# A change to a kernel

A Trainium2 kernel in Tile for eight cores. Each change is traced through the code before it is run; then its result is given, and at the end why.

## The reference

~~~python
import math
import jax, jax.numpy as jnp
from jax import lax
import numpy as np
D_MODEL = 2048
BATCH = 1
SEQ = 256
DEPTH = 1
DIFF_HEADS = 8
DIFF_HEAD_DIM = 64
DIFF_V_DIM = 2 * DIFF_HEAD_DIM
DIFF_WIDTH = DIFF_HEADS * DIFF_V_DIM
SWA_Q_HEADS = 16
SWA_KV_HEADS = 4
SWA_GROUP = SWA_Q_HEADS // SWA_KV_HEADS
SWA_HEAD_DIM = 64
SWA_WIDTH = SWA_Q_HEADS * SWA_HEAD_DIM
SWA_KV_WIDTH = SWA_KV_HEADS * SWA_HEAD_DIM
WINDOW = 128
Q_BLOCK = 128
D_FF = 5504
NORM_EPS = 1e-6
N_BRANCHES = 2
NEG_INF = -1e30
COL_SIZES = (DIFF_WIDTH, DIFF_WIDTH, DIFF_WIDTH, SWA_WIDTH, SWA_KV_WIDTH, SWA_KV_WIDTH, N_BRANCHES * D_MODEL)
IN_COLS = DIFF_WIDTH * 3 + SWA_WIDTH + 2 * SWA_KV_WIDTH + N_BRANCHES * D_MODEL
kernel_name = "hybrid_diffattn_swa_sink_gated_macaron"
def rmsnorm(x, g):
    xf = x.astype(jnp.float32)
    y = xf * lax.rsqrt(jnp.mean(xf * xf, axis=-1, keepdims=True) + NORM_EPS)
    return (y * g.astype(jnp.float32)).astype(x.dtype)
def alibi_slopes(n):
    return jnp.asarray(2.0 ** (-8.0 * np.arange(1, n + 1) / n), dtype=jnp.float32)
def swiglu(h, w_in, w_out):
    gu = h @ w_in
    g, u = jnp.split(gu, 2, axis=-1)
    return (jax.nn.silu(g) * u) @ w_out
def diff_attention(q, k, v, lam_params, subln, lam_init):
    B, S = q.shape[0], q.shape[1]
    nb = S // Q_BLOCK
    scale = DIFF_HEAD_DIM ** -0.5
    q = q.reshape(B, S, DIFF_HEADS, 2, DIFF_HEAD_DIM) * scale
    k = k.reshape(B, S, DIFF_HEADS, 2, DIFF_HEAD_DIM)
    v = v.reshape(B, S, DIFF_HEADS, DIFF_V_DIM)
    lp = lam_params.astype(jnp.float32)
    lam = jnp.exp(jnp.sum(lp[0] * lp[1])) - jnp.exp(jnp.sum(lp[2] * lp[3])) + lam_init
    slopes = alibi_slopes(DIFF_HEADS)
    k_pos = jnp.arange(S, dtype=jnp.int32)
    qb = jnp.moveaxis(q.reshape(B, nb, Q_BLOCK, DIFF_HEADS, 2, DIFF_HEAD_DIM), 1, 0)
    def body(args):
        qi, i = args
        s = jnp.einsum('bqhcd,bkhcd->bhcqk', qi, k).astype(jnp.float32)
        q_pos = i * Q_BLOCK + jnp.arange(Q_BLOCK, dtype=jnp.int32)
        dist_i = q_pos[:, None] - k_pos[None, :]
        dist = dist_i.astype(jnp.float32)
        bias = -slopes[:, None, None, None] * dist
        s = jnp.where(dist_i >= 0, s + bias, NEG_INF)
        p = jax.nn.softmax(s, axis=-1)
        a = p[:, :, 0] - lam * p[:, :, 1]
        return jnp.einsum('bhqk,bkhe->bqhe', a.astype(v.dtype), v)
    o = lax.map(body, (qb, jnp.arange(nb, dtype=jnp.int32)))
    o = jnp.moveaxis(o, 0, 1).reshape(B, S, DIFF_HEADS, DIFF_V_DIM)
    o = rmsnorm(o, subln) * (1.0 - lam_init)
    return o.reshape(B, S, DIFF_WIDTH)
def swa_attention(q, k, v, sinks):
    B, S = q.shape[0], q.shape[1]
    nb = S // Q_BLOCK
    scale = SWA_HEAD_DIM ** -0.5
    qb = (q * scale).reshape(B, nb, Q_BLOCK, SWA_KV_HEADS, SWA_GROUP, SWA_HEAD_DIM)
    kb = k.reshape(B, nb, Q_BLOCK, SWA_KV_HEADS, SWA_HEAD_DIM)
    vb = v.reshape(B, nb, Q_BLOCK, SWA_KV_HEADS, SWA_HEAD_DIM)
    pad = ((0, 0), (1, 0), (0, 0), (0, 0), (0, 0))
    kk = jnp.concatenate([jnp.pad(kb, pad)[:, :-1], kb], axis=2)
    vv = jnp.concatenate([jnp.pad(vb, pad)[:, :-1], vb], axis=2)
    s = jnp.einsum('bnqkgd,bnskd->bnkgqs', qb, kk).astype(jnp.float32)
    blk = jnp.arange(nb, dtype=jnp.int32)[:, None]
    q_pos = blk * Q_BLOCK + jnp.arange(Q_BLOCK, dtype=jnp.int32)[None, :]
    k_pos = blk * Q_BLOCK - Q_BLOCK + jnp.arange(2 * Q_BLOCK, dtype=jnp.int32)[None, :]
    dist_i = q_pos[:, :, None] - k_pos[:, None, :]
    mask = (dist_i >= 0) & (dist_i < WINDOW) & (k_pos[:, None, :] >= 0)
    slopes = alibi_slopes(SWA_Q_HEADS).reshape(SWA_KV_HEADS, SWA_GROUP)
    bias = -slopes[None, :, :, None, None] * dist_i.astype(jnp.float32)[:, None, None]
    s = jnp.where(mask[None, :, None, None], s + bias[None], NEG_INF)
    sink = jnp.broadcast_to(sinks.astype(jnp.float32).reshape(1, 1, SWA_KV_HEADS, SWA_GROUP, 1, 1),
                            s.shape[:-1] + (1,))
    p = jax.nn.softmax(jnp.concatenate([s, sink], axis=-1), axis=-1)[..., :-1]
    o = jnp.einsum('bnkgqs,bnskd->bnqkgd', p.astype(vv.dtype), vv)
    return o.reshape(B, S, SWA_WIDTH)
def setup_float32(seed: int = 0) -> dict:
    key = jax.random.key(0)
    ks = jax.random.split(key, 20)
    f32 = jnp.float32
    def w(k, shape, fan_in):
        return jax.random.normal(k, shape, f32) * (fan_in ** -0.5)
    def gain(k, dim):
        return 1.0 + 0.02 * jax.random.normal(k, (DEPTH, dim), f32)
    return {
        "x": jax.random.normal(ks[0], (BATCH, SEQ, D_MODEL), f32),
        "ffn1_norm_pre": gain(ks[1], D_MODEL),
        "ffn1_w_in": w(ks[2], (DEPTH, D_MODEL, 2 * D_FF), D_MODEL),
        "ffn1_w_out": w(ks[3], (DEPTH, D_FF, D_MODEL), D_FF),
        "ffn1_norm_post": gain(ks[4], D_MODEL),
        "mix_norm_pre": gain(ks[5], D_MODEL),
        "w_in": w(ks[6], (DEPTH, D_MODEL, IN_COLS), D_MODEL),
        "diff_lambda": 0.1 * jax.random.normal(ks[7], (DEPTH, 4, DIFF_HEAD_DIM), f32),
        "diff_subln": gain(ks[8], DIFF_V_DIM),
        "swa_sinks": 0.5 * jax.random.normal(ks[9], (DEPTH, SWA_Q_HEADS), f32),
        "w_branch_diff": w(ks[10], (DEPTH, DIFF_WIDTH, D_MODEL), DIFF_WIDTH),
        "w_branch_swa": w(ks[11], (DEPTH, SWA_WIDTH, D_MODEL), SWA_WIDTH),
        "w_out": w(ks[12], (DEPTH, D_MODEL, D_MODEL), D_MODEL),
        "mix_norm_post": gain(ks[13], D_MODEL),
        "ffn2_norm_pre": gain(ks[14], D_MODEL),
        "ffn2_w_in": w(ks[15], (DEPTH, D_MODEL, 2 * D_FF), D_MODEL),
        "ffn2_w_out": w(ks[16], (DEPTH, D_FF, D_MODEL), D_FF),
        "ffn2_norm_post": gain(ks[17], D_MODEL),
    }
def reference_float32(x, ffn1_norm_pre, ffn1_w_in, ffn1_w_out, ffn1_norm_post, mix_norm_pre, w_in,
              diff_lambda, diff_subln, swa_sinks, w_branch_diff, w_branch_swa, w_out,
              mix_norm_post, ffn2_norm_pre, ffn2_w_in, ffn2_w_out, ffn2_norm_post):
    split_idx = []
    acc = 0
    for c in COL_SIZES[:-1]:
        acc += c
        split_idx.append(acc)
    for l in range(DEPTH):
        lam_init = 0.8 - 0.6 * math.exp(-0.3 * l)
        h = rmsnorm(x, ffn1_norm_pre[l])
        x = x + 0.5 * rmsnorm(swiglu(h, ffn1_w_in[l], ffn1_w_out[l]), ffn1_norm_post[l])
        h = rmsnorm(x, mix_norm_pre[l])
        proj = h @ w_in[l]
        dq, dk, dv, sq, sk, sv, gates = jnp.split(proj, split_idx, axis=-1)
        B, S = x.shape[0], x.shape[1]
        sk = sk.reshape(B, S, SWA_KV_HEADS, SWA_HEAD_DIM)
        sv = sv.reshape(B, S, SWA_KV_HEADS, SWA_HEAD_DIM)
        ya = diff_attention(dq, dk, dv, diff_lambda[l], diff_subln[l], lam_init) @ w_branch_diff[l]
        yb = swa_attention(sq, sk, sv, swa_sinks[l]) @ w_branch_swa[l]
        ga, gb = jnp.split(gates, 2, axis=-1)
        y = (jax.nn.sigmoid(ga) * ya + jax.nn.sigmoid(gb) * yb) @ w_out[l]
        x = x + rmsnorm(y, mix_norm_post[l])
        h = rmsnorm(x, ffn2_norm_pre[l])
        x = x + 0.5 * rmsnorm(swiglu(h, ffn2_w_in[l], ffn2_w_out[l]), ffn2_norm_post[l])
    return x
_drawn_inputs = setup_float32
def setup_float32(seed=0):
    import zlib
    import numpy as np
    out = dict(_drawn_inputs(seed))
    spreads = {}
    factors = {'ffn1_norm_pre': 3.036,
     'ffn1_norm_post': 4.606,
     'diff_subln': 11.218,
     'swa_sinks': 17.708,
     'mix_norm_post': 10.917,
     'ffn2_norm_pre': 18.579,
     'ffn2_norm_post': 117.278}
    for name, (base, spread) in spreads.items():
        noise = np.random.default_rng([zlib.crc32(name.encode()), seed]).standard_normal(out[name].shape)
        drawn = base * np.exp(spread * noise) if base else spread * noise
        out[name] = __import__('jax').numpy.asarray(drawn.astype(out[name].dtype))
    for name, factor in factors.items():
        out[name] = (out[name] * factor).astype(out[name].dtype)
    return out
def setup_inputs():
    return {k: jnp.asarray(v).astype(jnp.bfloat16) for k, v in setup_float32(0).items()}
def reference(**inputs):
    out = reference_float32(**{k: v.astype(jnp.float32) for k, v in inputs.items()})
    return jax.tree.map(lambda v: v.astype(jnp.bfloat16), out)
~~~

## The kernel

This version passes the check below. Parts that the changes do not touch are left out, as marked.

~~~python
import math
import numpy as np
import concourse.bass as bass
from concourse import mybir
BF = mybir.dt.bfloat16
F32 = mybir.dt.float32
ACT = mybir.ActivationFunctionType
OP = mybir.AluOpType
AX = mybir.AxisListType
ET = mybir.EngineType
P = 128
NKT = 16
def pos(k):
    return (k % 2) * 8 + k // 2
DFF = 688
NJ = 6
EPS = 1e-6
ALL8 = ("core_a", "core_b", "hbm")
def input_shard_spec():
    return {
        "ffn1_w_out": (None, ALL8, None),
        "ffn2_w_out": (None, ALL8, None),
        "w_branch_diff": (None, None, ALL8),
        "w_branch_swa": (None, None, ALL8),
        "w_out": (None, ALL8, None),
        "swa_sinks": (None, ALL8),
    }
# ... lines 28 to 41 left out
def _consts_bf():
    import ml_dtypes
    c = np.zeros((P, 400), np.float32)
    c[:, 0:128] = np.eye(P)
    c[:, 128:256] = 1.0
    for p in range(P):
        c[p, 256 + p % 16] = 1.0
    e = np.zeros((P, 8, P), np.float32)
    for c_ in range(8):
        for p in range(P):
            e[p, c_, c_ * 16 + p % 16] = 1.0
    return np.concatenate([c[:, :272], e.reshape(P, 1024)], 1).astype(ml_dtypes.bfloat16)
def _own_sel():
    import ml_dtypes
    c = np.zeros((8, P, 16), np.float32)
    for r in range(8):
        for t in range(16):
            c[r, 16 * r + t, t] = 1.0
    return c.reshape(8 * P, 16).astype(ml_dtypes.bfloat16)
def kernel(tc, ins, outs):
    nc = tc.nc
    pid = nc.partition_id()
    out = outs[0]
    bias_d = nc.inline_tensor(_bias_table(), name="bias_tab")
# ... lines 66 to 74 left out
    ):
        def pa(dtype=F32):
            return ps.tile([P, 512 if dtype == F32 else 1024], dtype, tag="a", bufs=6, name="pa")
        def po(dtype=F32):
            return ps.tile([P, 512 if dtype == F32 else 1024], dtype, tag="o", bufs=2, name="po")
        loads = []
        def ld(out, in_, depth=None):
            d = nc.sync.dma_start(out=out, in_=in_)
            if depth is not None and len(loads) >= depth:
                tc.add_manual_dep(d.ins, loads[-depth].ins.name,
                                  mybir.DependencyInfo(mybir.DependencyClass.Sync, mybir.DependencyReason.DATA),
                                  reason="bounded load queue")
            loads.append(d)
        cbf = per.tile([P, 1296], BF, name="cbf")
        graw = per.tile([80, 128], BF, name="graw")
        xr = [per.tile([P, 2048], BF, name=f"xr{h}") for h in range(2)]
        W1 = [per.tile([P, 2, DFF], BF, name=f"w1_{k}") for k in range(NKT)]
        WR = per.tile([P, NKT, 2, 64], BF, name="wr")
        W2 = [per.tile([P, 2048], BF, name=f"w2_{j}") for j in range(NJ)]
        bias = per.tile([P, 3, 256], F32, name="bias")
        own = per.tile([P, 16], BF, name="own")
        subln = per.tile([P, 128], BF, name="subln")
        lamr = per.tile([P, 256], BF, name="lamr")
        snk = per.tile([P, 2], BF, name="snk")
        WM = [per.tile([P, 4, 1152], BF, name=f"wm{g}") for g in range(4)]
        WO = per.tile([P, 2, 2048], BF, name="wo")
        gains = per.tile([P, 96], F32, name="gains")
        gperm = per.tile([P, 96], F32, name="gperm")
        gpp = per.tile([P, 2, 16], F32, name="gpp")
        gfin = per.tile([P, 256], BF, name="gfin")
        XT = [per.tile([P, NKT, P], BF, name=f"xt{h}") for h in range(2)]
        RB = [per.tile([P, P], F32, name=f"rb{h}") for h in range(2)]
        RR0 = [per.tile([P, 1], F32, name=f"rr{h}") for h in range(2)]
        XRES = [per.tile([P, NKT, 16], F32, name=f"xres{h}") for h in range(2)]
        identf = per.tile([P, P], F32, name="identf")
        onesf = per.tile([P, P], F32, name="onesf")
        modf = per.tile([P, P], F32, name="modf")
        cst = per.tile([P, 4], F32, name="cst")
        KT = per.tile([P, 2, 2, P], BF, name="kt_all")
        QZ = [per.tile([P, 4, P], BF, name=f"qz{h}") for h in range(2)]
        VV = per.tile([P, 2, 192], BF, name="vv")
        GT = [per.tile([P, 4, P], F32, name=f"gt{h}") for h in range(2)]
        RCV = [per.tile([P, 2048], BF, name=f"rcv{h}") for h in range(2)]
        HB = [per.tile([P, 2048], BF, name=f"hb{h}") for h in range(2)]
        OBT = [per.tile([P, 2048], BF, name=f"ob{h}") for h in range(2)]
        RBX = [[per.tile([P, P], F32, name=f"rbx{s}{h}") for h in range(2)] for s in range(2)]
        OB = [t[:].rearrange("p (r f) -> p r f", r=8) for t in OBT]
        FB = HB
        YP = xr
        WB = [XT[i][:].rearrange("p k t -> p (k t)").rearrange("p (r c) -> p r c", r=8) for i in range(2)]
# ... lines 125 to 128 left out
        def warm(n):
            o = po()
            for _ in range(n):
                nc.tensor.matmul(o[:], wz[:, 0:P], wz, start=True, stop=True)
        nc.scalar.dma_start(out=graw[0:16, :], in_=ins["ffn1_norm_pre"][0, :].rearrange("(k d) -> k d", k=16))
        ld(cbf[:, 0:272], cbf_d[:, 0:272])
        for q in range(2):
            ld(xr[0][:, q * 1024:(q + 1) * 1024], x[0, 0:128, q * 1024:(q + 1) * 1024])
        for i, n in enumerate(["ffn1_norm_post", "mix_norm_pre", "mix_norm_post", "ffn2_norm_pre"]):
            nc.scalar.dma_start(out=graw[16 * i + 16:16 * i + 32, :], in_=ins[n][0, :].rearrange("(k d) -> k d", k=16))
        nc.scalar.preload_act_table_set("natural_log_exp_and_others")
        HT = [per.tile([P, NJ, P], BF, name=f"ht{h}") for h in range(2)]
# ... lines 141 to 144 left out
        for h in range(2):
            nc.gpsimd.memset(QZ[h][:].rearrange("p a t -> p (a t)"), 0.0)
        def load_w1(name, depth, mid=None):
            src = ins[name][0].rearrange("k (g c) -> k g c", g=2)
            for k in range(NKT):
                if depth is None:
                    ld(W1[k][:], src[k * P:(k + 1) * P, :, bass.ds(pid * DFF, DFF)])
                else:
                    for g in range(2):
                        ld(W1[k][:, g, :], src[k * P:(k + 1) * P, g, bass.ds(pid * DFF, DFF)], depth)
                if mid and k in mid:
                    mid[k]()
        def pack_rem(k):
            nc.gpsimd.tensor_copy(WR[:, k, :, 0:48], W1[k][:, :, 640:DFF])
        def load_w2(name, depth):
            w = 1024 if depth is None else 512
            for q in range(2048 // w):
                for j in range(NJ):
                    n = min(P, DFF - j * P)
                    cs = slice(q * w, q * w + w)
                    ld(W2[j][:n, cs], ins[name][0, j * P:j * P + n, cs], depth)
        def load_x1():
            ld(xr[1][:], x[0, 128:256, :])
            ld(own[:], own_d[bass.ds(pid * P, P), :])
        load_w1("ffn1_w_in", None, {1: load_x1})
        load_w2("ffn1_w_out", None)
        wi = ins["w_in"][0]
        half = pid // 2
        D, DG, DB = 4, 4, 5
        def load_qkv():
            for g in range(4):
                if g == 2:
                    ld(lamr[:], ins["diff_lambda"].rearrange("o a d -> o (a d)").broadcast_to([P, 256]))
                    ld(snk[:], ins["swa_sinks"][0:1, :].broadcast_to([P, 2]))
                    ld(subln[:], ins["diff_subln"][0:1, :].broadcast_to([P, 128]))
                rows = wi[g * 512:(g + 1) * 512, :].rearrange("(k p) c -> p k c", p=P)
                for k in range(4):
                    ld(WM[g][:, k, 0:512].rearrange("p (s c) -> p s c", s=4),
                       rows[:, k, 0:4096].rearrange("p (s c) -> p s c", s=4)[:, :, bass.ds(pid * 128, 128)], D)
                for s in range(2):
                    ld(WM[g][:, :, 512 + 64 * s:576 + 64 * s], rows[:, :, bass.ds(half * 64 + (4096 + 256 * s), 64)], D)
        def load_gates():
            for s in range(2):
                for g in range(4):
                    rows = wi[g * 512:(g + 1) * 512, :].rearrange("(k p) c -> p k c", p=P)
                    ld(WM[g][:, :, 640 + 256 * s:896 + 256 * s],
                       rows[:, :, bass.ds(pid * 256 + (4608 + 2048 * s), 256)], DG)
        def load_small():
            ld(bias[:].rearrange("p a b -> p (a b)"), bias_d[bass.ds(pid * P, P), :], D)
        def load_branch():
            for i, n in enumerate(["w_branch_diff", "w_branch_swa"]):
                for q in range(4):
                    ld(WB[i][:, 2 * q:2 * q + 2, :], ins[n][0, 256 * q:256 * q + 256, :].rearrange("(k p) c -> p k c", p=P), DB)
            for q in range(4):
                for j in range(2):
                    ld(WO[:, j, q * 512:(q + 1) * 512], ins["w_out"][0, j * P:(j + 1) * P, q * 512:(q + 1) * 512], DB)
        def load_late_small():
            ld(cbf[:, 272:1296], cbf_d[:, 272:1296], D)
            for c in range(8):
                ld(gfin[16 * c:16 * c + 16, :], ins["ffn2_norm_post"][0:1, 256 * c:256 * c + 256].broadcast_to([16, 256]), D)
        load_qkv()
        load_small()
        load_gates()
        GN = {n: i for i, n in enumerate(["pre1", "post1", "prem", "postm", "pre2"])}
        G1 = gains[:, 0:16]
        def gq(n):
            return gperm[:, 16 * GN[n]:16 * GN[n] + 16]
        for i, v in enumerate([EPS, math.log(0.5), math.log(0.8)]):
            nc.vector.memset(cst[:, i:i + 1], v)
        LB = {1.0: 0.0, 0.5: cst[:, 1:2], 0.8: cst[:, 2:3]}
        def rpow(dst, src, n, post):
            nc.scalar.activation(dst, src, ACT.Ln, bias=cst[:, 0:1], scale=1.0 / n)
            nc.scalar.activation(dst, dst, ACT.Exp, bias=LB[post], scale=-0.5)
        def sigm(dst, src):
            nc.vector.tensor_scalar(src, src, -43.0, None, OP.max)
            nc.scalar.activation(dst, src, ACT.Exp, scale=-1.0)
            nc.scalar.activation(dst, dst, ACT.Ln, bias=1.0)
            nc.scalar.activation(dst, dst, ACT.Exp, scale=-1.0)
# ... lines 223 to 226 left out
        def gains_rest():
            gp = po(BF)
            nc.tensor.transpose(gp[:, 0:80], graw[:], ident[0:80, 0:80])
            nc.vector.tensor_copy(gains[:, 16:80], gp[:, 16:80])
            nc.vector.tensor_copy(gperm[:, 0:80].rearrange("p (n j c) -> p n j c", n=5, j=2), gains[:, 0:80].rearrange("p (n c j) -> p n j c", n=5, j=2))
            nc.vector.tensor_tensor(gpp[:, 0, :], gq("post1"), gq("prem"), OP.mult)
            nc.vector.tensor_tensor(gpp[:, 1, :], gq("postm"), gq("pre2"), OP.mult)
        def stage0_t(h):
            for q in range(2):
                tp = po(BF)
                for k in range(8):
                    kk = q * 8 + k
                    nc.tensor.transpose(tp[:, k * P:(k + 1) * P], xr[h][:, kk * P:(kk + 1) * P], ident)
                for q2 in range(2):
                    ks = slice(q * 8 + q2 * 4, q * 8 + q2 * 4 + 4)
                    nc.vector.tensor_tensor(
                        XT[h][:, ks, :], tp[:, q2 * 512:(q2 + 1) * 512].rearrange("p (k t) -> p k t", k=4),
                        G1[:, ks].unsqueeze(2).broadcast_to([P, 4, P]), OP.mult)
        def stage0_ss(h):
            ss = wk.tile([P, 1], F32, name="ss0")
            nc.scalar.activation(WO[:, h, :], xr[h][:], ACT.Square, accum_out=ss[:])
            rpow(RR0[h][:], ss[:], 2048, 1.0)
            return ss
        def stage0_s(h):
            dg = wk.tile([P, P], F32, bufs=1, name="dg")
            nc.vector.tensor_scalar(dg[:], identf[:], RR0[h][:], None, OP.mult)
            rp = po()
            nc.tensor.matmul(rp[:, 0:128], onesf[:], dg[:], start=True, stop=True)
            nc.scalar.copy(RB[h][:], rp[:, 0:128])
            op_ = po()
            for k in range(NKT):
                nc.tensor.matmul(op_[:, pos(k) * 16:(pos(k) + 1) * 16], xr[h][:, k * P:(k + 1) * P], own[:], start=True, stop=True)
            nc.scalar.copy(XRES[h][:].rearrange("p k t -> p (k t)"), op_[:, 0:256])
        class FfnIn:
            def __init__(self, h, xsrc):
                self.x = xsrc
                self.hT = HT[h]
                self.b = [pa() for _ in range(3)]
            def k(self, k):
                for t in range(10):
                    nc.tensor.matmul(
                        self.b[t // 4][:, (t % 4) * P:(t % 4 + 1) * P], W1[k][:, t % 2, (t // 2) * P:(t // 2 + 1) * P], self.x(k),
                        start=(k == 0 and t % 4 == 0), stop=(k == NKT - 1), skip_group_check=True)
            def rem(self):
                for k in range(NKT):
                    nc.tensor.matmul(self.b[2][:, 2 * P:3 * P], WR[:, k].rearrange("p g c -> p (g c)"), self.x(k),
                                     start=False, stop=(k == NKT - 1), skip_group_check=True)
            def silu(self, rb):
# ... lines 275 to 282 left out
                def fin(i, g1, th):
                    gg, uu, hh, n, c = parts[i]
                    nc.vector.tensor_tensor(th[:n], th[:n], g1[:n], OP.mult)
                    nc.vector.tensor_tensor(hh, uu, th[:n], OP.mult)
                prev = None
                gs = wk.tile([P, 4, P], F32, tag="k2a", bufs=1, name="gs")
                ts = wk.tile([P, 4, P], F32, tag="k2b", bufs=1, name="ts")
                for i, (gg, uu, hh, n, c) in enumerate(parts):
                    if i < 2:
                        g1, th = gs[:, 2 * i:2 * i + 2, :], ts[:, 2 * i:2 * i + 2, :]
                    else:
                        g1 = wk.tile([P, c, P], F32, tag=f"g1{i}", bufs=1, name="g1")
                        th = wk.tile([P, c, P], F32, tag=f"th{i}", bufs=1, name="th")
                    nc.vector.tensor_tensor(g1[:n], gg, rb[:n, :].unsqueeze(1).broadcast_to([n, c, P]), OP.mult)
                    sigm(th[:n], g1[:n])
                    if prev:
                        fin(*prev)
                    prev = (i, g1, th)
                    yield
                fin(*prev)
                yield
        with tc.collective(replica_groups=G8, shared_outs=[t[:] for t in [*RCV, *HB, *OBT, *RBX[0], *RBX[1]]], sems=26) as cc:
            sems = list(cc.sems)
            def send(dst, src, **kw):
                s = sems.pop(0)
                inc = cc.remote_dma_broadcast_einops(dst, src, remote_sem=s, **kw)
                cc.wait_inc(s, inc, acquire=[dst])
            def project(h, lhs, rhs, nk, rr, alloc):
                yp = YP[h]
                sc = rr if rr is not None else 1.0
                for c in range(8):
                    cs = slice(c * 256, c * 256 + 256)
                    o = alloc()
                    for j in range(nk):
                        nc.tensor.matmul(o[:, 0:256], lhs(j), rhs(j)[:, cs], start=(j == 0), stop=(j == nk - 1))
                        if j < nk - 1:
                            yield
                    if c % 2 == 0:
                        nc.vector.tensor_scalar(yp[:, cs], o[:, 0:256], sc, None, OP.mult)
                    else:
                        nc.scalar.mul(yp[:, cs], o[:, 0:256], sc)
                    if c in (3, 7):
                        hs = slice((c - 3) * 256, (c + 1) * 256)
                        send(RCV[h][:, hs], yp[:, hs], rearrange="R (S p) f -> S (R p) f")
                    yield
            def ffn_out(h, hT, rr):
                return project(h, lambda j: hT[:, j, :], lambda j: W2[j][:, :], NJ, rr, pa)
            def colsum(src):
                sq = wk.tile([P, 256], BF, tag="sq", name="sq")
                nc.scalar.activation(sq[:], src, ACT.Square)
                return sq
            def colsum_mm(sq):
                sp = po()
                for k in range(NKT):
                    nc.tensor.matmul(sp[:, 0:16], ones, sq[:, k * 16:(k + 1) * 16], start=(k == 0), stop=(k == NKT - 1))
                return sp
            def b16(v):
                return v.unsqueeze(1).broadcast_to([P, NKT, 16])
            def bk(v):
                return v.unsqueeze(2).broadcast_to([P, NKT, 16])
            RRX = {}
            def chain(s, h, post, pre, scale):
                rcv = RCV[h]
                xgp = wk.tile([P, NKT, 16], F32, tag="xgp", name="xgp")
                nc.gpsimd.tensor_tensor(xgp[:], XRES[h][:], bk(gq(pre)), OP.mult)
                q3 = wk.tile([P, NKT, 3, 16], BF, tag="q3", bufs=1, name="q3")
                nc.gpsimd.tensor_tensor(q3[:, :, 2, :], XRES[h][:], XRES[h][:], OP.mult)
                yield
                yt = po()
                for k in range(NKT):
# ... lines 353 to 355 left out
                yg = wk.tile([P, NKT, 16], F32, tag="yg", bufs=1, name="yg")
                nc.vector.tensor_tensor(yg[:], y3, bk(gpp[:, s, :]), OP.mult)
                yx = wk.tile([P, NKT, 16], F32, tag="yx", bufs=1, name="yx")
                nc.vector.tensor_tensor(yx[:], y3, bk(gq(post)), OP.mult)
                nc.scalar.activation(q3[:, :, 1, :], yx[:], ACT.Square)
                nc.vector.tensor_tensor(q3[:, :, 0, :], yx[:], XRES[h][:], OP.mult)
                yield
                sp = colsum_mm(sq)
                r = wk.tile([P, 16], F32, tag="r", name="r")
                rpow(r[:], sp[:, 0:16], 2048, scale)
                nc.vector.tensor_tensor(yg[:], yg[:], b16(r[:]), OP.mult)
                hn = wk.tile([P, NKT, 16], BF, tag="hn", name="hn")
                nc.vector.tensor_tensor(hn[:], yg[:], xgp[:], OP.add)
                send(HB[h][:].rearrange("p (r f) -> p r f", r=8), hn[:].rearrange("p k t -> p (k t)"), repeat="R p f -> S p R f")
                yield
                s3 = po()
                for k in range(NKT):
                    nc.tensor.matmul(s3[:, 0:48], ones, q3[:, k].rearrange("p a t -> p (a t)"), start=(k == 0), stop=(k == NKT - 1))
                u = wk.tile([P, 16], F32, tag="u", name="u")
# ... lines 375 to 379 left out
                r2 = wk.tile([P, 16], F32, tag="r2", name="r2")
# ... lines 381 to 383 left out
                nc.gpsimd.tensor_tensor(XRES[h][:], yx[:], XRES[h][:], OP.add)
                yield
                rp = po()
                nc.tensor.matmul(rp[:, 0:1], RBX[s][h][0:1, :], onesf[0:1, 0:1], start=True, stop=True)
                rr = wk.tile([P, 2], F32, tag=f"rrx{s}", name="rr")
                nc.scalar.copy(rr[:, 0:1], rp[:, 0:1])
                nc.scalar.mul(rr[:, 1:2], rp[:, 0:1], 0.125)
                RRX[s, h] = rr
                yield
            def final_res(h):
                xt = pa()
                for j in range(2):
                    nc.tensor.transpose(xt[:, j * P:(j + 1) * P], XRES[h][:, j * 8:(j + 1) * 8, :].rearrange("p k t -> p (k t)"), identf[:])
                xf = wk.tile([P, NKT, 16], F32, tag="xgp", name="xf")
                nc.scalar.copy(xf[:].rearrange("p k t -> p (k t)"), xt[:, 0:256])
                return xf
            def final_norm(h, xf):
                rcv = RCV[h]
                yt = pa()
                for c in range(8):
                    nc.tensor.matmul(yt[:, 0:256], selc[:, c, :], rcv[:, c * 256:(c + 1) * 256], start=(c == 0), stop=(c == 7))
                jq = wk.tile([P, 256], BF, tag="sq", name="jq")
                sf = wk.tile([P, 1], F32, tag="sf", name="sf")
                RRX["sq", h] = nc.scalar.activation(jq[:], yt[:, 0:256], ACT.Square, accum_out=sf[:])
                yg = wk.tile([P, 256], F32, tag="yg", bufs=1, name="ygf")
                nc.vector.tensor_tensor(yg[:], yt[:, 0:256], gfin[:], OP.mult)
                yield
                sp = pa()
                nc.tensor.matmul(sp[:, 0:1], modf[:], sf[:], start=True, stop=True)
                r = wk.tile([P, 1], F32, tag="rf", name="rf")
                rpow(r[:], sp[:, 0:1], 2048, 0.5)
                xff = xf[:].rearrange("p k t -> p (k t)")
                xo = wk.tile([P, 256], BF, tag="xo", name="xo")
                nc.vector.scalar_tensor_tensor(xo[:], yg[:], r[:], xff, OP.mult, OP.add)
                for q in range(2):
                    send(FB[h][:, q * 1024:(q + 1) * 1024], xo[64 * q:64 * q + 64, :], repeat="R (c t) f -> S (R t) (c f)", sizes={"c": 4})
                    if h == 1:
                        store(1, q)
                yield
            def store(h, q, after=None):
                cs = slice(q * 1024, q * 1024 + 1024)
                d = nc.sync.dma_start(out=out[0, h * P:(h + 1) * P, cs], in_=FB[h][:, cs])
                if after is not None:
                    tc.add_manual_dep(d.ins, after.ins.name,
                                      mybir.DependencyInfo(mybir.DependencyClass.Sync, mybir.DependencyReason.DATA),
                                      reason="store behind the last exchange")
            def hsrc(h):
                return lambda k: HB[h][:].rearrange("p (r f) -> p r f", r=8)[:, :, pos(k) * 16:(pos(k) + 1) * 16]
            def wm(k):
                return WM[k // 4][:, k % 4, :]
            def mix_unit(o, col, h):
                hs = hsrc(h)
                for k in range(NKT):
                    nc.tensor.matmul(o, wm(k)[:, col:col + P], hs(k), start=(k == 0), stop=(k == NKT - 1))
                    if k == 7:
                        yield
            QV = {}
            def qkv(h):
                for br, (ck, cq) in enumerate(((128, 0), (512, 384))):
                    qk = pa()
                    QV[h, br] = qk
                    yield from mix_unit(qk[:, 0:P], ck, h)
                    yield
                    yield from mix_unit(qk[:, P:2 * P], cq, h)
                    nc.scalar.copy(QZ[h][0:64, 2 * br, :], qk[0:64, P:2 * P])
                    nc.scalar.copy(QZ[h][64:128, 2 * br + 1, :], qk[64:128, P:2 * P])
                    if br == 1:
                        vt = wk.tile([P, 2, P], BF, tag="vt", name="vt")
                        QV[h, 3] = vt
                        nc.scalar.copy(vt[64:128, 1, :], qk[64:128, 0:P])
                    yield
                v = pa()
                yield from mix_unit(v[:, 0:P], 256, h)
                nc.scalar.copy(vt[:, 0, :], v[:, 0:128])
                yield
            def qkv_k(h):
                hs = hsrc(h)
                q0, q1, v = pa(), pa(), pa()
                QV[h, 0], QV[h, 1] = q0, q1
                cols = [(q0, 0, 128), (q0, P, 0), (q1, 0, 512), (q1, P, 384), (v, 0, 256)]
                for k in range(NKT):
                    for t, o, c in cols:
                        nc.tensor.matmul(t[:, o:o + P], wm(k)[:, c:c + P], hs(k), start=(k == 0 and o == 0), stop=(k == NKT - 1), skip_group_check=True)
                    if k < NKT - 1:
                        yield
                vt = wk.tile([P, 2, P], BF, tag="vt", name="vt")
                QV[h, 3] = vt
                nc.scalar.copy(QZ[h][0:64, 0, :], q0[0:64, P:2 * P])
                nc.scalar.copy(QZ[h][64:128, 1, :], q0[64:128, P:2 * P])
                nc.scalar.copy(QZ[h][0:64, 2, :], q1[0:64, P:2 * P])
                nc.scalar.copy(QZ[h][64:128, 3, :], q1[64:128, P:2 * P])
                nc.scalar.copy(vt[64:128, 1, :], q1[64:128, 0:P])
                nc.scalar.copy(vt[:, 0, :], v[:, 0:128])
                yield
            def k_evac(h, br):
                qk = QV[h, br]
                rb = RBX[0][h]
                if br == 0:
                    nc.vector.tensor_tensor(KT[:, 0, h, :], qk[:, 0:P], rb[:], OP.mult)
                else:
                    nc.vector.tensor_tensor(KT[0:64, 1, h, :], qk[0:64, 0:P], rb[0:64, :], OP.mult)
                    nc.vector.tensor_tensor(KT[64:128, 1, h, :], qk[0:64, 0:P], rb[0:64, :], OP.mult)
            def v_tr(h):
                vt = QV[h, 3]
                vp = po(BF)
                nc.tensor.transpose(vp[:, 0:P], vt[:, 0, :], ident)
                nc.tensor.transpose(vp[:, P:P + 64], vt[64:128, 1, :], ident[64:128, 64:128])
                nc.scalar.mul(VV[:, h, :], vp[:, 0:192], RRX[0, h][:, 0:1])
            GP = {}
            def gates(h):
                for q in range(2):
                    g = pa()
                    GP[h, q] = g
                    for i in range(2):
                        yield from mix_unit(g[:, i * P:(i + 1) * P], 640 + (2 * q + i) * P, h)
                        yield
            def g_evac(h, q):
                rbb = RBX[0][h][:].unsqueeze(1).broadcast_to([P, 2, P])
                gt = GT[h][:, 2 * q:2 * q + 2, :]
                nc.vector.tensor_tensor(gt, GP[h, q][:, 0:2 * P].rearrange("p (a t) -> p a t", a=2), rbb, OP.mult)
                sigm(gt, gt)
            def attention(h):
                W = P * (h + 1)
                nb = h + 1
                bs = slice(256 - W, 256)
                pp = wk.tile([P, 4, 256], BF, tag="k2a", bufs=1, name="pp")
                den = wk.tile([P, 4], F32, tag="den", name="den")
                nm = wk.tile([P, 4], F32, tag="nm", name="nm")
                for br in range(2):
                    s = pa()
                    s3 = s[:, 0:2 * W].rearrange("p (c k) -> p c k", c=2)
                    kk = KT[:, br, 0:nb, :].rearrange("p b t -> p (b t)")
                    for c in range(2):
                        nc.tensor.matmul(s3[:, c, :], QZ[h][:, 2 * br + c, :], kk, start=True, stop=True)
                    sb = wk.tile([P, 2, 256], F32, tag="sb", name="sb")
                    bb = bias[:, 0:1, bs].broadcast_to([P, 2, W]) if br == 0 else bias[:, 1:3, bs]
                    nc.vector.scalar_tensor_tensor(sb[:, :, 0:W], s3, RRX[0, h][:, 1:2], bb, OP.mult, OP.add)
                    nmb = nm[:, 2 * br:2 * br + 2]
                    nc.vector.tensor_reduce(nmb, sb[:, :, 0:W], axis=AX.X, op=OP.max, negate=True)
                    if br == 1:
                        nc.vector.tensor_tensor(nmb, nmb, nsnk[:], OP.min)
                        es = wk.tile([P, 2], F32, tag="es", name="es")
                        nc.vector.tensor_tensor(es[:], snkf[:], nm[:, 2:4], OP.add)
                    for c in range(2):
                        i = 2 * br + c
                        nc.scalar.activation(pp[:, i, 0:W], sb[:, c, 0:W], ACT.Exp, bias=nm[:, i:i + 1], accum_out=den[:, i:i + 1])
                    if br == 1:
                        nc.scalar.activation(es[:], es[:], ACT.Exp)
                    yield
                tp = [None, None]
                aT = wk.tile([P, 8, P], BF, tag="k2b", bufs=1, name="aT")
                n = 2 * nb * P
                for br in range(2):
                    tp = pa(BF)
                    for c in range(2):
                        for b in range(nb):
                            o = (c * nb + b) * P
                            nc.tensor.transpose(tp[:, o:o + P], pp[:, 2 * br + c, b * P:(b + 1) * P], ident)
                    dst = aT[:, 2 * br * nb:2 * (br + 1) * nb, :].rearrange("p a t -> p (a t)")
                    if br == 0:
                        nc.vector.tensor_copy(dst, tp[:, 0:n])
                    else:
                        nc.scalar.copy(dst, tp[:, 0:n])
                    yield
                nc.vector.tensor_tensor(den[:, 2:4], den[:, 2:4], es[:], OP.add)
                rec = wk.tile([P, 4], F32, tag="rec", name="rec")
# ... lines 550 to 552 left out
                for c in range(4):
                    lo, hi, vs = ((0, 128, slice(0, 128)), (128, 256, slice(0, 128)), (256, 320, slice(128, 192)), (320, 384, slice(128, 192)))[c]
                    for b in range(nb):
                        nc.tensor.matmul(o[:, lo:hi], aT[:, c * nb + b, :], VV[:, b, vs], start=(b == 0), stop=(b == nb - 1))
                t1 = wk.tile([P, P], F32, tag="t1", bufs=1, name="t1")
                nc.scalar.mul(t1[:], o[:, 128:256], rec[:, 1:2])
                od = wk.tile([P, P], F32, tag="od", bufs=1, name="od")
                nc.vector.scalar_tensor_tensor(od[:], o[:, 0:128], rec[:, 0:1], t1[:], OP.mult, OP.add)
                jk = wk.tile([P, P], F32, tag="jk", bufs=1, name="jk")
                so = wk.tile([P, 1], F32, tag="so", name="so")
                nc.scalar.activation(jk[:], od[:], ACT.Square, accum_out=so[:])
                ro = wk.tile([P, 1], F32, tag="ro", name="ro")
                rpow(ro[:], so[:], 128, 0.8)
                on = wk.tile([P, 256], BF, tag="on", name="on")
                for c in range(2):
                    nc.vector.tensor_scalar(on[:, 128 + 64 * c:192 + 64 * c], o[:, 256 + 64 * c:320 + 64 * c], rec[:, 2 + c:3 + c], None, OP.mult)
                nc.vector.scalar_tensor_tensor(on[:, 0:128], od[:], ro[:], subln[:], OP.mult, OP.mult)
                yield
                tq = po(BF)
                for c in range(2):
                    nc.tensor.transpose(tq[:, c * P:(c + 1) * P], on[:, c * P:(c + 1) * P], ident)
                oT = wk.tile([P, 256], BF, tag="oT", name="oT")
                nc.vector.tensor_copy(oT[:], tq[:, 0:256])
                send(OB[h], oT[:], repeat="R p f -> S p R f")
                yield
            ZT = {}
            def branch(h, alloc):
                b = alloc()
                for br in range(2):
                    for m in range(2):
                        i = 2 * br + m
                        for r in range(8):
                            nc.tensor.matmul(b[:, i * P:(i + 1) * P], WB[br][:, r, m * P:(m + 1) * P],
                                             OB[h][:, r, br * P:(br + 1) * P], start=(r == 0), stop=(r == 7))
                zz = wk.tile([P, 2, 256], F32, tag="sb", name="zz")
                nc.vector.tensor_tensor(zz[:].rearrange("p a t -> p (a t)"), b[:], GT[h][:].rearrange("p a t -> p (a t)"), OP.mult)
                zT = wk.tile([P, 2, P], BF, tag="zT", name="zT")
                nc.vector.tensor_tensor(zT[:].rearrange("p a t -> p (a t)"), zz[:, 0, :], zz[:, 1, :], OP.add)
                ZT[h] = zT
            def w_out(h, alloc):
                return project(h, lambda j: ZT[h][:, j, :], lambda j: WO[:, j, :], 2, None, alloc)
            def drain(g):
                for _ in g:
                    pass
            def adv(g, n=1):
                for _ in range(n):
                    next(g)
# ... lines 600 to 602 left out
            stage0_ss(0)
            fa = FfnIn(0, lambda k: XT[0][:, k, :])
            fb = FfnIn(1, lambda k: XT[1][:, k, :])
            for k in range(NKT):
                pack_rem(k)
            for k in range(10):
                fa.k(k)
                if k == 1:
                    stage0_t(1)
# ... lines 612 to 618 left out
                if k >= 2:
                    fb.k(k - 2)
            for k in range(10, NKT):
                fa.k(k)
            fa.rem()
            drain(fa.silu(RB[0]))
            for k in range(8, NKT):
                fb.k(k)
            fb.rem()
            load_branch()
            load_w1("ffn2_w_in", DB)
            oA = ffn_out(0, fa.hT, RR0[0][:])
            sB = fb.silu(RB[1])
            adv(sB, 2)
            adv(oA, 12)
# ... lines 634 to 636 left out
            adv(oA, 24)
            cA = chain(0, 0, "post1", "prem", 0.5)
            next(cA)
            lamf = per.tile([P, 2, 64], F32, name="lamf")
            lv = lamr[:].rearrange("p (a b d) -> p a b d", a=2, b=2)
            lam2 = per.tile([P, 2], F32, name="lam2")
            lame = per.tile([P, 2], F32, name="lame")
            nlam = per.tile([P, 1], F32, name="nlam")
            snkf = per.tile([P, 2], F32, name="snkf")
            nsnk = per.tile([P, 2], F32, name="nsnk")
            def small_consts():
                nc.vector.tensor_tensor(lamf[:], lv[:, :, 0, :], lv[:, :, 1, :], OP.mult)
                nc.vector.tensor_reduce(lam2[:], lamf[:], axis=AX.X, op=OP.add)
                nc.scalar.activation(lame[:], lam2[:], ACT.Exp)
                nc.vector.scalar_tensor_tensor(nlam[:], lame[:, 1:2], -0.2, lame[:, 0:1], OP.add, OP.subtract)
                nc.vector.tensor_copy(snkf[:], snk[:])
                nc.vector.tensor_scalar(nsnk[:], snk[:], -1.0, None, OP.mult)
                nc.vector.tensor_copy(modf[:].rearrange("p (c t) -> p c t", c=8), sel.unsqueeze(1).broadcast_to([P, 8, 16]))
            def run(seq):
                for w in seq.split():
                    n, _, c = w.partition("*")
                    for _ in range(int(c or 1)):
                        st = STEP[n]
                        if callable(st):
                            st()
                        else:
                            next(st)
            oB = ffn_out(1, fb.hT, RR0[1][:])
            cB = chain(0, 1, "post1", "prem", 0.5)
            cA1 = chain(1, 0, "postm", "pre2", 1.0)
            cB1 = chain(1, 1, "postm", "pre2", 1.0)
            def tail_loads():
                load_w2("ffn2_w_out", DB)
                load_late_small()
            F = {}
            def fstep(h):
                if h not in F:
                    F[h] = [FfnIn(h, hsrc(h)), 0]
                f = F[h]
                f[0].k(f[1])
                if h == 0:
                    pack_rem(f[1])
                f[1] += 1
            STEP = dict(
                oB=oB, cA=cA, cB=cB, cA1=cA1, cB1=cB1, W2=tail_loads, consts=small_consts,
                qA=qkv_k(0), qB=qkv(1), aA=attention(0), aB=attention(1), gA=gates(0), gB=gates(1),
                kA0=lambda: k_evac(0, 0), kA1=lambda: k_evac(0, 1), kB0=lambda: k_evac(1, 0), kB1=lambda: k_evac(1, 1),
                vA=lambda: v_tr(0), vB=lambda: v_tr(1),
                eA0=lambda: g_evac(0, 0), eA1=lambda: g_evac(0, 1), eB0=lambda: g_evac(1, 0), eB1=lambda: g_evac(1, 1),
                brA=lambda: branch(0, pa), brB=lambda: branch(1, po),
                wA=w_out(0, pa), wB=w_out(1, po),
                fa=lambda: fstep(0), fb=lambda: fstep(1),
            )
            run("""
                oB*17 cA oB*5 cA oB*3 cA oB*23 W2 cB
                qA*6 consts qA*4 cB qA*2 cB qA*2 cB qA*2 cA
                kA0 kA1 aA aA qB*4 aA vA aA kB0 cB gA aA aB gA*3 aA qB*4 kB1 aB eA0 qB*2
                gA*2 aB vB gA*2 aB eA1 brA aB gB*2
                wA*16 aB gB*4 cA1 cA1 eB0 cA1 gB*2 cA1 eB1
                brB fa*2 wB*4 fa wB*4 fa wB*4 fa wB*4 cB1
                fa*3 cA1 fa cB1 fa cB1 fa*4 cB1 fb*2 fa*2 cB1
            """)
            fa, fb, nb = F[0][0], F[1][0], F[1][1]
            fa.rem()
            drain(fa.silu(RBX[1][0]))
            for k in range(nb, NKT):
                fb.k(k)
            fb.rem()
            oA = ffn_out(0, fa.hT, RRX[1, 0][:, 0:1])
            sB = fb.silu(RBX[1][1])
            adv(sB, 2)
            adv(oA, 12)
            adv(sB, 1)
            adv(oA, 12)
            adv(sB, 2)
            drain(oA)
            xf0 = final_res(0)
            xf1 = final_res(1)
            oB = ffn_out(1, fb.hT, RRX[1, 1][:, 0:1])
            nA = final_norm(0, xf0)
            nB = final_norm(1, xf1)
            adv(oB, 20)
            next(nA)
# ... lines 720 to 727 left out
~~~

## The check

Each version is built for the chip and then run in the instruction-level simulator with its race detector on. The run must end, and the outputs must be finite and agree with the reference within bounds. A version can fail by a data race, a semaphore race, a deadlock, NaN or inf, wrong values, a read of memory that it has not written, or a refusal by the build. The simulator fills memory that was never written with NaN and refuses most reads of bytes that still belong to an earlier tile. Tile gives a tile its slot at its first write; tiles of one tag take their slots in the order in which the code first writes them, while other ready work may be reordered; a deadlock over slots is found when the kernel is built.

## Change 1, to the kernel above

~~~diff
--- before.py
+++ after.py
@@ -170,7 +170,7 @@
         load_w2("ffn1_w_out", None)
         wi = ins["w_in"][0]
         half = pid // 2
-        D, DG, DB = 4, 4, 5
+        D, DG, DB = 4, 3, 5
         def load_qkv():
             for g in range(4):
                 if g == 2:
@@ -438,29 +438,11 @@
                     if k == 7:
                         yield
             QV = {}
-            def qkv(h):
-                for br, (ck, cq) in enumerate(((128, 0), (512, 384))):
-                    qk = pa()
-                    QV[h, br] = qk
-                    yield from mix_unit(qk[:, 0:P], ck, h)
-                    yield
-                    yield from mix_unit(qk[:, P:2 * P], cq, h)
-                    nc.scalar.copy(QZ[h][0:64, 2 * br, :], qk[0:64, P:2 * P])
-                    nc.scalar.copy(QZ[h][64:128, 2 * br + 1, :], qk[64:128, P:2 * P])
-                    if br == 1:
-                        vt = wk.tile([P, 2, P], BF, tag="vt", name="vt")
-                        QV[h, 3] = vt
-                        nc.scalar.copy(vt[64:128, 1, :], qk[64:128, 0:P])
-                    yield
-                v = pa()
-                yield from mix_unit(v[:, 0:P], 256, h)
-                nc.scalar.copy(vt[:, 0, :], v[:, 0:128])
-                yield
             def qkv_k(h):
                 hs = hsrc(h)
-                q0, q1, v = pa(), pa(), pa()
-                QV[h, 0], QV[h, 1] = q0, q1
-                cols = [(q0, 0, 128), (q0, P, 0), (q1, 0, 512), (q1, P, 384), (v, 0, 256)]
+                kk, qq, v = pa(), pa(), pa()
+                QV[h] = kk
+                cols = [(kk, 0, 128), (qq, 0, 0), (kk, P, 512), (qq, P, 384), (v, 0, 256)]
                 for k in range(NKT):
                     for t, o, c in cols:
                         nc.tensor.matmul(t[:, o:o + P], wm(k)[:, c:c + P], hs(k), start=(k == 0 and o == 0), stop=(k == NKT - 1), skip_group_check=True)
@@ -468,21 +450,18 @@
                         yield
                 vt = wk.tile([P, 2, P], BF, tag="vt", name="vt")
                 QV[h, 3] = vt
-                nc.scalar.copy(QZ[h][0:64, 0, :], q0[0:64, P:2 * P])
-                nc.scalar.copy(QZ[h][64:128, 1, :], q0[64:128, P:2 * P])
-                nc.scalar.copy(QZ[h][0:64, 2, :], q1[0:64, P:2 * P])
-                nc.scalar.copy(QZ[h][64:128, 3, :], q1[64:128, P:2 * P])
-                nc.scalar.copy(vt[64:128, 1, :], q1[64:128, 0:P])
+                for c in range(4):
+                    ps_ = slice(64 * (c % 2), 64 * (c % 2) + 64)
+                    nc.scalar.copy(QZ[h][ps_, c, :], qq[ps_, (c // 2) * P:(c // 2 + 1) * P])
                 nc.scalar.copy(vt[:, 0, :], v[:, 0:128])
                 yield
-            def k_evac(h, br):
-                qk = QV[h, br]
+            def k_evac(h):
+                kk = QV[h]
                 rb = RBX[0][h]
-                if br == 0:
-                    nc.vector.tensor_tensor(KT[:, 0, h, :], qk[:, 0:P], rb[:], OP.mult)
-                else:
-                    nc.vector.tensor_tensor(KT[0:64, 1, h, :], qk[0:64, 0:P], rb[0:64, :], OP.mult)
-                    nc.vector.tensor_tensor(KT[64:128, 1, h, :], qk[0:64, 0:P], rb[0:64, :], OP.mult)
+                nc.vector.tensor_tensor(KT[:, 0, h, :], kk[:, 0:P], rb[:], OP.mult)
+                nc.vector.tensor_tensor(KT[0:64, 1, h, :], kk[0:64, P:2 * P], rb[0:64, :], OP.mult)
+                nc.vector.tensor_tensor(KT[64:128, 1, h, :], kk[0:64, P:2 * P], rb[0:64, :], OP.mult)
+                nc.vector.tensor_copy(QV[h, 3][64:128, 1, :], kk[64:128, P:2 * P])
             def v_tr(h):
                 vt = QV[h, 3]
                 vp = po(BF)
@@ -679,8 +658,8 @@
                 f[1] += 1
             STEP = dict(
                 oB=oB, cA=cA, cB=cB, cA1=cA1, cB1=cB1, W2=tail_loads, consts=small_consts,
-                qA=qkv_k(0), qB=qkv(1), aA=attention(0), aB=attention(1), gA=gates(0), gB=gates(1),
-                kA0=lambda: k_evac(0, 0), kA1=lambda: k_evac(0, 1), kB0=lambda: k_evac(1, 0), kB1=lambda: k_evac(1, 1),
+                qA=qkv_k(0), qB=qkv_k(1), aA=attention(0), aB=attention(1), gA=gates(0), gB=gates(1),
+                kA=lambda: k_evac(0), kB=lambda: k_evac(1),
                 vA=lambda: v_tr(0), vB=lambda: v_tr(1),
                 eA0=lambda: g_evac(0, 0), eA1=lambda: g_evac(0, 1), eB0=lambda: g_evac(1, 0), eB1=lambda: g_evac(1, 1),
                 brA=lambda: branch(0, pa), brB=lambda: branch(1, po),
@@ -689,12 +668,12 @@
             )
             run("""
                 oB*17 cA oB*5 cA oB*3 cA oB*23 W2 cB
-                qA*6 consts qA*4 cB qA*2 cB qA*2 cB qA*2 cA
-                kA0 kA1 aA aA qB*4 aA vA aA kB0 cB gA aA aB gA*3 aA qB*4 kB1 aB eA0 qB*2
-                gA*2 aB vB gA*2 aB eA1 brA aB gB*2
-                wA*16 aB gB*4 cA1 cA1 eB0 cA1 gB*2 cA1 eB1
-                brB fa*2 wB*4 fa wB*4 fa wB*4 fa wB*4 cB1
-                fa*3 cA1 fa cB1 fa cB1 fa*4 cB1 fb*2 fa*2 cB1
+                qA*6 consts qA*4 cB qA*2 cB qA*4 cA
+                kA aA aA qB cB qB*4 aA vA qB aA qB*3 aA qB*5 aA qB*2 cB
+                kB aB aB gA*4 aB vB gA*2 aB eA0 gA*2 eA1 brA gB
+                wA*16 aB gB*3 aB cA1 gB*2 cA1 gB*2 cA1 eB0 eB1
+                brB cA1 wB*8 fa wB*4 fa wB*4 cB1
+                fa*3 cA1 fa*3 cB1 fa cB1 fa*4 cB1 fb*2 fa*2 cB1
             """)
             fa, fb, nb = F[0][0], F[1][0], F[1][1]
             fa.rem()
~~~

### Trace

1. The hunks, in order.
   - `D, DG, DB = 4, 3, 5`: depth of the gate weight loads, `WM[g]` columns 640 on.
   - `qkv` is removed. It used three `pa` banks for half 1.
   - `qkv_k`: tiles `kk, qq, v` of tag "a"; `kk` holds K of both branches, `qq` holds Q. `QV[h]` is now `kk`. There are four scalar copies into `QZ`, and one into `vt[:, 0, :]`.
   - `k_evac(h)`: three multiplies into `KT`, plus a new `tensor_copy` into `vt[64:128, 1, :]`.
   - `STEP`: `qB=qkv_k(1)`; `kA`, `kB` replace four names.
   - The `run` string is reordered.

2. `DG`. Does the smaller depth close a cycle? `ld` adds a dependency on `loads[-depth]`, an earlier load on the same sync queue. Depth 3 names a later one of the earlier loads than depth 4 did. The edge still points backwards, so it only delays.

3. PSUM flags in `qkv_k`. Does a second region of a bank lose its sums? The order at k=0 is kk@0 (start), qq@0 (start), kk@128 (no start), qq@128 (no start), v@0 (start). The Trainium skill's PSUM page says a starting matmul clears the bits of the whole bank on its quadrants, and a later one without start overwrites where the bit is clear. So kk@128 overwrites at k=0 and adds at k=1..15. No start follows in that bank. Each output is 128 fp32 columns of a 512-column bank.

4. Contents of `kk` and `qq`. The old pairs were (K column 128, Q column 0) and (K 512, Q 384). Now kk = {128, 512} and qq = {0, 384}. The `QZ` loop gives c=0: rows 0:64, qq 0:128; c=1: rows 64:128, qq 0:128; c=2: rows 0:64, qq 128:256; c=3: rows 64:128, qq 128:256. These match the removed copies. `KT` branch 1 reads `kk[0:64, P:2P]`, the SWA K; rows 64:128 are the SWA V, since WM columns 576:640 are loaded at s=1.

5. `vt[64:128, 1, :]`. Who writes it before `v_tr`? Now `k_evac` does, through `QV[h, 3][64:128, 1, :]`, from PSUM rows 64:128 to SBUF rows 64:128 on VectorE; reading fp32 PSUM and writing bf16 SBUF is allowed. `QV[h, 3]` is set in the last `qkv_k` step. In the string, `kA` follows 16 `qA` steps and `vA` follows `kA`; `kB` follows the last `qB` and `vB` follows `kB`. `v_tr` reads only rows 64:128 of index 1, so the unwritten lower rows stay unread. Keys `QV[h]` and `QV[h, 3]` are distinct, and no printed reader of `QV[h, 0]` remains.

6. Generator counts against the string.
   - `qkv_k` yields 15 times plus once: 16. qA: 6+4+2+4 = 16. qB: 1+4+1+3+5+2 = 16.
   - Chain: the old string advances each five times (cA once outside). New cA 1+4, cB 5, cA1 5, cB1 5.
   - Attention: printed yields 2+2+1+1 = 6. aA 2+1+1+1+1 = 6; aB 2+1+1+1+1 = 6.
   - Gates: 4 units by 2 = 8. gA 4+2+2 = 8; gB 1+3+2+2 = 8.
   - `project` with nk=2: 8 by 2 = 16. wA 16; wB 8+4+4 = 16.
   - Remaining: `oB`, whose part of the string is unchanged, and `fa` and `fb`.

7. `fa` count. In the old string the line with `brB` has 2+1+1+1 = 5, and the last line 3+1+1+4+2 = 11; the total is 16 = NKT. In the new string, `brB cA1 wB*8 fa wB*4 fa wB*4 cB1` has 2. `fa*3 cA1 fa*3 cB1 fa cB1 fa*4 cB1 fb*2 fa*2 cB1` has 3+3+1+4+2 = 13. The total is 15.

8. Is the sixteenth issued elsewhere? `fstep(0)` starts at `f[1] = 0`; 15 calls run `f[0].k(0)` to `f[0].k(14)` and `pack_rem(0)` to `pack_rem(14)`. After `run` the code is `fa, fb, nb = F[0][0], F[1][0], F[1][1]`, then `fa.rem()` and `drain(fa.silu(RBX[1][0]))`. Only `fb` has a catch-up loop, `for k in range(nb, NKT): fb.k(k)`, with nb = 2. So `fa.k(15)` never runs, and no omitted line lies between these statements.

9. What the missing step does. For half 0 in the second FFN, the three banks of gate and up sums lack the contribution of `W1[15]` with `hsrc(0)(15)`: 128 of the 2048 contraction rows, for 640 of the 688 columns per core and part. `rem()` still runs all 16 k for the last 48 columns, but reads `WR[:, 15]` as packed in the first FFN, because `pack_rem(15)` was not repeated. Those bytes are written and belong to the persistent `WR`, so they are finite and stale. `fb.rem()` reads the same stale `WR[:, 15]`, so half 1 is touched too.

10. Could the missing step show as another failure first? The unclosed `stop=True` is in matmuls with `skip_group_check=True`, and the skill's PSUM page says `last_mm` has no observable effect on the hardware. `fa.k(0)` and `rem()` wrote every region that `silu` reads, so no byte it reads is unwritten. `silu` reads finite partial sums. NaN has no source here.

11. Slots of tag "a", six banks. `qA` holds 3; after its last step only `kk` lives until `kA`. `qB` holds 3 while aA takes one `s` or `tp` at a time. Then gA takes 2, `brA` 1, wA one at a time beside gB's first bank. eB0 and eB1 free gB's two banks before `fa` takes 3, and `fb` takes the last 3. Tag "k2a": aB's `pp` comes after aA's transposes. No cycle appears.

12. Exchange order. `HB[0]` is resent in cA1's third step. That follows wA, which needs `GT[0]` and so all gA reads on each core; HB[1] likewise follows gB through `brB` and wB. `fa` begins after the third cA1, and `fb` after the third cB1. These orders hold. Parts of attention, chain and silu are left out; nothing here rests on them.

13. Size of the error. Dropping one sixteenth of a random contraction leaves roughly a quarter of the rms missing in each gate and up value of half 0. The result goes through `ffn2_norm_post`, scaled by 117.278, so the final FFN term dominates the output. The post-norm does not cancel a change of direction.

14. Weighing. The reworked K/Q layout, the moved `vt` write and the slots hold. One fault is certain on every schedule: the schedule string issues 15 of 16 `fa` steps, and the remainder weights for k=15 stay those of the first FFN. The forecast is a run that ends with finite but wrong output, mainly in tokens 0 to 127.

Verdict before the run: it gives wrong values (chance of passing: 3 in 100).

### Result

The version gave wrong values.

~~~text
AssertionError: relative error 2.659748e-01 > 2e-2
assert 0.265974767729981 < 0.02
~~~

## Trying a fix

Steps 7 to 9 found this fault. The 0.265974767729981 against 0.02 is the output error left when `fa.k(15)` and `pack_rem(15)` never run. The schedule must supply a sixteenth `fa` before `fa.rem()`; the last group keeps that order.

~~~diff
--- before.py
+++ after.py
@@ -674,5 +674,5 @@
                 wA*16 aB gB*3 aB cA1 gB*2 cA1 gB*2 cA1 eB0 eB1
                 brB cA1 wB*8 fa wB*4 fa wB*4 cB1
-                fa*3 cA1 fa*3 cB1 fa cB1 fa*4 cB1 fb*2 fa*2 cB1
+                fa*3 cA1 fa*3 cB1 fa cB1 fa*4 cB1 fb*2 fa*3 cB1
             """)
             fa, fb, nb = F[0][0], F[1][0], F[1][1]
~~~

The counts become 2 + 14 = 16 `fa` steps, so `W1[15]` enters the sums and `WR[:, 15]` is repacked before both `rem()` calls. The added step allocates no tile and reads `HB[0]` and `W1[15]`, already awaited like their neighbours. The other generator counts match their yields. What remains is a second fault in left-out lines that the wrong values hid, which looks unlikely. Chance of passing: 93 in 100.

The patched version passed the check.

The pass confirms that the sixteenth `fa` step was all that the check missed, and that the reworked `qkv_k` and `k_evac` stand with it. It was not run on a chip. The patch cures the fault and gives up no part of the change. A catch-up loop for `fa` before `fa.rem()`, with `pack_rem(k)` in it, would be another place.

## Why change 1 failed

The rule is in the code: the schedule string is an unrolled count, and each `fa` in it runs one `k` of `fstep(0)`, so the string has to name `fa` exactly `NKT` times. Before the change its last two lines held 5 and 11. Nothing guards the count: `fstep` is a plain callable, and no loop after the string runs the remaining `fa` steps. A chip would execute the same 15 steps and give the same wrong sums; not run.

The trace in hindsight. The forecast was right. Step 7's count decided it, and step 8 closed the way out. Recounted: qA 16, qB 16, aA 6, aB 6, gA 8, gB 8, wA 16, wB 16, and cA, cB, cA1, cB1 five each, as step 6 has them. Step 2 holds: `loads[-3]` replaces `loads[-4]`, and both name a load that the code issued before. Steps 11 and 12 partly rest on left-out lines of attention, chain and silu, so step 12's "nothing here rests on them" says too much: the allocation of attention's output tile `o`, for one, is not printed. The pass bears them out for the patched version, which keeps the new order except for one added step.

To carry over. When a change rewrites a schedule string that steps counters or generators, sum every name's steps against its loop bound, and see whether code after the string runs the remainder.
